# A change to a kernel

A Trainium2 kernel in raw Bass. Each change is traced through the code before it is run; then its result is given, and at the end why.

## The inputs

From the reference program:

~~~python
D_MODEL = 1024
BATCH = 1
SEQ = 512
DEPTH = 2
DEC_BATCH = 1
DEC_SEQ = 64
PAST_LEN = 512
CHUNK = 64
Q_BLOCK = 128
HEAD_DIM = 64
N_HEADS = (3 * D_MODEL // 4) // HEAD_DIM
MIX_WIDTH = N_HEADS * HEAD_DIM
MEM_WIDTH = D_MODEL // 4
N_MEM_HEADS = MEM_WIDTH // HEAD_DIM
N_MEM = 256
D_FF = -(-8 * D_MODEL // (3 * 256)) * 256
N_FOX = (DEPTH + 1) // 2
N_SB = DEPTH // 2
FOX_IN = 3 * MIX_WIDTH + N_HEADS + MEM_WIDTH
SB_IN = 3 * MIX_WIDTH + MEM_WIDTH
EPS = 1e-6
SCALE = HEAD_DIM ** -0.5
kernel_name = "fox_stickbreak_memory_streaming_step"
_drawn_inputs = setup_inputs
def setup_inputs(seed: int = 0) -> dict:
    key = jax.random.key(seed)
    ks = jax.random.split(key, 24)
    nrm = lambda k, shape, s=1.0: jax.random.normal(k, shape, jnp.float32) * s
    return {
        "x_prompt": nrm(ks[0], (BATCH, SEQ, D_MODEL)),
        "x_sample": nrm(ks[1], (DEC_BATCH, DEC_SEQ, D_MODEL)),
        "mem_prompt": nrm(ks[2], (BATCH, N_MEM, D_MODEL)),
        "cache_fox_k": nrm(ks[3], (N_FOX, DEC_BATCH, PAST_LEN, N_HEADS, HEAD_DIM)),
        "cache_fox_v": nrm(ks[4], (N_FOX, DEC_BATCH, PAST_LEN, N_HEADS, HEAD_DIM)),
        "cache_fox_logf": jax.nn.log_sigmoid(2.0 + nrm(ks[5], (N_FOX, DEC_BATCH, PAST_LEN, N_HEADS))),
        "cache_sb_k": nrm(ks[6], (N_SB, DEC_BATCH, PAST_LEN, N_HEADS, HEAD_DIM)),
        "cache_sb_v": nrm(ks[7], (N_SB, DEC_BATCH, PAST_LEN, N_HEADS, HEAD_DIM)),
        "cache_mem_k": nrm(ks[8], (DEPTH, DEC_BATCH, N_MEM, N_MEM_HEADS, HEAD_DIM)),
        "cache_mem_v": nrm(ks[9], (DEPTH, DEC_BATCH, N_MEM, N_MEM_HEADS, HEAD_DIM)),
        "g_mix": 1.0 + nrm(ks[10], (DEPTH, D_MODEL), 0.02),
        "w_in_fox": nrm(ks[11], (N_FOX, D_MODEL, FOX_IN), D_MODEL ** -0.5),
        "b_f": 2.0 + nrm(ks[12], (N_FOX, N_HEADS), 0.5),
        "w_in_sb": nrm(ks[13], (N_SB, D_MODEL, SB_IN), D_MODEL ** -0.5),
        "g_mem": 1.0 + nrm(ks[14], (DEPTH, D_MODEL), 0.02),
        "w_mem_kv": nrm(ks[15], (DEPTH, D_MODEL, 2 * MEM_WIDTH), D_MODEL ** -0.5),
        "w_out": nrm(ks[16], (DEPTH, MIX_WIDTH + MEM_WIDTH, D_MODEL), (MIX_WIDTH + MEM_WIDTH) ** -0.5),
        "g_ffn": 1.0 + nrm(ks[17], (DEPTH, D_MODEL), 0.02),
        "w_gate_up": nrm(ks[18], (DEPTH, D_MODEL, 2 * D_FF), D_MODEL ** -0.5),
        "w_down": nrm(ks[19], (DEPTH, D_FF, D_MODEL), D_FF ** -0.5),
        "g_final": 1.0 + nrm(ks[20], (D_MODEL,), 0.02),
    }
def setup_inputs(seed=0):
    import zlib
    import numpy as np
    out = dict(_drawn_inputs(seed))
    spreads = {}
    factors = {'g_mem': 2.76, 'g_ffn': 2.871, 'g_final': 8.632, 'cache_sb_k': 8.0, 'cache_sb_v': 3.172}
    for name, (base, spread) in spreads.items():
        noise = np.random.default_rng([zlib.crc32(name.encode()), seed]).standard_normal(out[name].shape)
        drawn = base * np.exp(spread * noise) if base else spread * noise
        out[name] = __import__('jax').numpy.asarray(drawn.astype(out[name].dtype))
    for name, factor in factors.items():
        out[name] = (out[name] * factor).astype(out[name].dtype)
    return out
~~~

## The kernel

This version passes the check below. Parts that the changes do not touch are left out, as marked.

~~~python
from contextlib import ExitStack
import concourse.bass as bass
import concourse.mybir as mybir
import numpy as np
from concourse.alu_op_type import AluOpType as ALU
F32 = mybir.dt.float32
F32R = mybir.dt.float32r
BF16 = mybir.dt.bfloat16
ACT = mybir.ActivationFunctionType
AX = mybir.AxisListType.X
P = 128
D_MODEL = 1024
SEQ = 512
DEC = 64
PAST = 512
DEPTH = 2
HD = 64
HEADS = 12
# ... lines 19 to 22 left out
SCALE = HD ** -0.5
BIG = 1e30
TOK = DEC + SEQ
HALF = TOK // 2
KT = D_MODEL // P
FT = D_FF // P
PAIRS = HEADS // 2
MEM_PAIRS = MEM_HEADS // 2
QT = SEQ // P
MB = N_MEM // P
KEYS_S = PAST + DEC
SLAB = KT * P
IN_TILES = 2 + 3 * PAIRS
OUT_TILES = KT
GU_TILES = 2 * FT
CHUNKS = (6, 8, 8)
# ... lines 39 to 45 left out
MKV_TILES = 4
MKV_SLABS = DEPTH * MKV_TILES
LAYER_TILES = IN_TILES + OUT_TILES + GU_TILES
LAYER_SLABS = IN_TILES + OUT_TILES + GU_TILES
ATTNS = MEM_PAIRS + PAIRS
UNITS = 2 * QT + 1
C_ID, C_MEAN, C_FOX, C_FOXS, C_SBN, C_SBNS, C_END = 0, 128, 256, 384, 448, 576, 640
SPARE = range(2, MKV_SLABS)
X_BESIDE = ((), (0,), (1, 2), (3,), (4,), (5,), (6,), (7,))
# ... lines 55 to 58 left out
def build(nc, x_t, mem_t, w_mkv, w_in, w_f, w_out, w_gu, w_dn, gains, b_f, ck, cv, clf, cmk, cmv,
# ... lines 60 to 80 left out
    mask_b = sb("mask_b", [P, 2, P + DEC], BF16)
# ... lines 82 to 89 left out
    qs = [at(f"qs{i}", [P, 2 * DEC]) for i in range(2)]
    kb = [at(f"kb{i}", [P, PAST + TOK]) for i in range(2)]
    vcs = at("vcs", [P, 2, QT, P])
    vs = at("vs", [P, 2, QT, P])
    vc, v = ([t[:, i] for i in range(2)] for t in (vcs, vs))
    vn = [at(f"vn{i}", [P, P]) for i in range(2)]
    vf_z = at("vf_z", [P, DEC + TOK])
    vf = vf_z[:, DEC:]
    pt = [at(f"pt{i}", [P, QT, SEQ]) for i in range(2)]
    pts = at("pts", [P, QT * P + P])
# ... lines 100 to 123 left out
    f_hi = sb("f_hi", [P, PRODUCTS, QT, HALF], F32R)
    f_lo = sb("f_lo", [P, PRODUCTS, QT, HALF], F32R)
# ... lines 126 to 136 left out
    psum = lambda name, shape: ctx.enter_context(nc.psum_tensor(name, shape, F32))
    acc = psum("acc", [P, 2, 2, 512])
    score = psum("score", [P, 2, 512])
    turned = psum("turned", [P, 512])
# ... lines 141 to 165 left out
    qkv_ready = sem("qkv_ready")
    cache_in = [sem(f"cache_in{i}") for i in range(2)]
    cum_in = [sem(f"cum_in{i}") for i in range(2)]
    kv_stored = sem("kv_stored")
# ... lines 170 to 209 left out
    def raw(s, par, cols=SLAB):
# ... lines 211 to 213 left out
    def mem_bank(s):
        return acc[:, s % 2, s // 2 % 2, 0:N_MEM]
    def layer_slab(layer):
        return MKV_SLABS + layer * LAYER_SLABS
    def gu_slab(layer):
        return layer_slab(layer) + IN_TILES + OUT_TILES
    def layer_tile(layer):
        return MKV_SLABS + layer * LAYER_TILES
    LAYER_USE = [2, 8 + ATTNS * UNITS, 12 + 2 * ATTNS * UNITS]
    def attn_use(layer, a):
        return LAYER_USE[layer] + (4 if layer == 0 else 2) + a * UNITS
    MEM_ROUNDS = 2 * QT + 1
# ... lines 226 to 232 stand in the diff
            self.stick = layer == 1 and not mem
            self.pair = None if mem else a - MEM_PAIRS
            self.o_tile = PAIRS + a if mem else a - MEM_PAIRS
            self.unit = (a + layer * ATTNS) * UNITS
            self.use = attn_use(layer, a)
            start = 2 * DEPTH + layer * LAYER_ROUNDS
            self.round = a * MEM_ROUNDS + start if mem else \
                a * PAIR_ROUNDS + (start + MEM_PAIRS * (MEM_ROUNDS - PAIR_ROUNDS))
            self.out = (a + layer * ATTNS) * 2
            self.qkv = layer * IN_TILES + a + 1 if mem else a * 3 + (layer * IN_TILES - 1)
            self.qk = self.qkv if mem else self.qkv - 1
            self.caches = (half + (layer * ATTNS // 2 + 1)) * 32
            self.cums = half * 64
            self.tiles = tiles
# ... lines 247 to 257 stand in the diff
            return (self.par + u) % 2
        def used(self, u):
            return self.use + (u + 1)
        def parts(self, u):
            w = self.width(u)
            if w > 512:
                return [(score[:, self.buf(u), 0:PAST], slice(0, PAST)), (out_ps[:, 0:DEC], slice(PAST, w))]
            return [(score[:, self.buf(u), 0:w], slice(0, w))]
        def width(self, u):
            if u == 2 * QT:
# ... lines 268 to 283 stand in the diff
        for i in range((PAIRS - 2) // 2):
            odd, even = pair(i + 1, 1, 8, i), pair(i + 2, 0, 11, i)
            call(odd, pair(i + 1, 0, 5, i), even)
            call(even, odd, pair(i + 2, 1, 14, i))
        call(last, pair(ATTNS // 2 - 1, 0, 5), None)
    def f_tile(j):
        chunk = max(c for c in range(len(CHUNKS)) if CHUNK0[c] <= j)
        i, odd = divmod(j - CHUNK0[chunk], 2)
        return CHUNK0[chunk] + odd * (CHUNKS[chunk] // 2) + i
    def tail(layer, chunk):
        return (layer * len(CHUNKS) + chunk) * 5
    TAIL = ((5, 4), (3, 2), (6, 5), (4, 3), (7, 6))
# ... lines 296 to 306 left out
    def d_bank(pair, r):
        if r % 2 == 0:
            return score[:, pair % 2, 0:HALF]
        return turned[:, 0:HALF] if r == 3 else out_ps[:, 0:HALF]
    block = ctx.enter_context(nc.Block())
    @block.sync
    def _(sp):
        def slab(s, par, src, cols=SLAB):
# ... lines 315 to 319 left out
        def cache(layer, half, par, mem):
            c = Call(layer, half, par, mem)
# ... lines 322 to 338 left out
            sp.dma_start(vc[par][:, :, :], cv[layer, bass.ds(c.pair, 1)].rearrange("a p (j c) -> (a p) j c", j=QT)) \
# ... lines 340 to 342 left out
        for n in range(2):
            tiles = slice(n * KT // 2, (n + 1) * KT // 2)
            sp.dma_start(m_raw[:, tiles, :], mem_t[:, tiles, :]).then_inc(mem_in[n], 16)
# ... lines 346 to 350 left out
        for s in range(4, MKV_SLABS):
            slab(s, s % 2, w_mkv[1, s % MKV_TILES])
# ... lines 353 to 355 left out
        for layer in range(DEPTH):
# ... lines 357 to 362 left out
            else:
                sp.wait_ge(wlo_made, MKV_SLABS)
# ... lines 365 to 370 left out
            for i in range((PAIRS - 2) // 2):
# ... lines 372 to 378 left out
            with sp.Fori(0, OUT_TILES // 2) as i:
                for j in range(2):
                    slab(i * 2 + (s0 + IN_TILES + j), j,
# ... lines 382 to 384 left out
            def blocks(chunk, m):
                pair, cols = d_pair(layer, chunk, m), CHUNKS[chunk] * HD
                k0 = CHUNK0[chunk] * P
                first, second = slice(k0, k0 + cols), slice(k0 + cols, k0 + 2 * cols)
# ... lines 389 to 391 left out
                sp.dma_start(d_raw[:, 0:2, 0:cols],
                             w_dn[layer, 2 * m:2 * m + 2, :, first].rearrange("a p c -> p a c")).then_inc(d_in[0], 16)
# ... lines 394 to 404 left out
            for chunk, count in enumerate(CHUNKS):
# ... lines 406 to 408 left out
                if chunk == 0:
                    sp.wait_ge(slab_done, gu_slab(layer))
                    sp.wait_ge(kv_stored, 32 * PAIRS * (layer + 1))
# ... lines 412 to 419 left out
        for i, cols in enumerate((slice(HALF, TOK), slice(0, HALF))):
# ... lines 421 to 424 left out
        sp.wait_ge(kv_stored, 32 * DEPTH * PAIRS)
        sp.wait_ge(mem_stored, 16 * MKV_SLABS)
        sp.wait_ge(lf_stored, 16)
    @block.gpsimd
    def _(pool):
        def low(s, par, cols=SLAB):
# ... lines 431 to 440 left out
        def zero_rows(layer):
            tiles = [vf_z[:, 0:DEC]]
            for par in range(2):
                tiles += [qs[par][HD:P, 0:DEC], qs[par][0:HD, DEC:]]
                if layer:
                    tiles += [qz[HD:P, par, 0, :], qz[0:HD, par, 1, :]]
            for n, tile in enumerate(tiles):
# ... lines 448 to 451 left out
        pool.wait_ge(wlo_made, MKV_SLABS)
        low(MKV_SLABS, 0)
# ... lines 454 to 458 left out
        for layer in range(DEPTH):
# ... lines 460 to 465 left out
            with pool.Fori(1, IN_TILES // 2) as i:
                for j in range(2):
                    low(i * 2 + (s0 + j), j)
            for m in range(OUT_TILES):
                if m == 2:
                    pool.wait_ge(wlo_made, s0 + IN_TILES + 3)
                else:
                    low(s0 + IN_TILES + m, m % 2)
# ... lines 474 to 478 left out
            def sums(chunk, m):
# ... lines 480 to 482 left out
                def first():
# ... lines 484 to 501 left out
                return first, second, third, fourth
            for chunk, count in enumerate(CHUNKS):
                ahead = 2 * (CHUNK0[chunk] + count)
                nxt = [t for t in range(ahead, ahead + 2) if t < GU_TILES or layer < DEPTH - 1]
                first, second, third, fourth = sums(chunk, 0)
                for t in range(2 * CHUNK0[chunk] + 2, ahead):
                    if t == ahead - 1:
                        first()
# ... lines 510 to 528 left out
    def _(pe):
        def passes(par, k, hi, lo, tpar, first, last):
# ... lines 531 to 533 left out
            for n, (w, a) in enumerate(parts):
                for h, (c0, c1) in enumerate(cuts):
                    mm = pe.matmul(acc[:, tpar, h, 0:c1 - c0], w[par][:, k * P:(k + 1) * P], a[:, c0:c1],
                                   start=first and n == 0, stop=last and n == 2)
# ... lines 538 to 541 left out
        def product(s, t, par, tpar, hi, lo, kts=KT, k0=0, first=True, last=True, before=None):
            begin(s, t)
            for k in range(kts):
                if before is not None:
                    before(k0 + k)
                mm = passes(par, k, hi[:, k0 + k, :], lo[:, k0 + k, :], tpar,
                            first and k == 0, last and k == kts - 1)
            mm.then_inc(slab_done, 1)
        def norm_sum(norm, use):
            pe.wait_ge(sq_added, (KT - 1) * (norm + 1))
            pe.wait_ge(score_free, use)
            for h in range(2):
                pe.matmul(score[:, h, 0:HALF], mean, sumsq[:, h * HALF:(h + 1) * HALF],
                          start=True, stop=True).then_inc(score_ready, 1)
        def turn_mem(s):
            n = 2 * (s // MKV_TILES) + s % 2
            pe.wait_ge(mem_kv, s + 1)
            at_least(pe, turned_free, n)
            for j in range(MB):
                mm = pe.transpose(turned[:, j * P:(j + 1) * P], mvt[:, n, j * P:(j + 1) * P], ident)
            mm.then_inc(turned_ready, 1)
        for s in range(MKV_SLABS):
            layer = s // MKV_TILES
            pe.wait_ge(wlo_made, s + 1)
            at_least(pe, acc_free, s + 1 - MEM_RING)
            for k in range(KT):
                pe.wait_ge(m_lo_made, KT * layer + k + 1)
                cols = slice(k * P, (k + 1) * P)
                for n, (w, a) in enumerate(((w_hi, m_hi), (w_hi, m_lo), (w_lo, m_hi))):
                    mm = pe.matmul(mem_bank(s), w[s % 2][:, cols], a[layer][:, k, :],
                                   start=k == 0 and n == 0, stop=k == KT - 1 and n == 2)
            mm.then_inc(slab_done, 1)
            if s == 1:
                pe.wait_ge(const_in, 16)
                for k in range(KT):
# ... lines 577 to 584 stand in the diff
            return pe.matmul(out[:, out.shape[-1] - width:], ident_b[:, :], mask, start=False, stop=True)
        def scores(c, i):
            if i == 0:
                pe.wait_ge(qkv_ready, c.qk)
            pe.wait_ge(score_free, c.use + 2 * i)
            keys, own = (mk[:, c.layer, c.par, :], 0) if c.mem else (kb[c.par], KEYS_S)
            cols = slice(DEC + i * P, DEC + (i + 1) * P)
            outs = [score[:, c.buf(2 * i + hd), 0:c.width(2 * i)] for hd in range(2)]
            for hd in range(2):
                rows = slice(hd * HD, (hd + 1) * HD)
                mm = pe.matmul(outs[hd], q[c.par][rows, cols], keys[rows, own:own + c.width(2 * i)],
                               start=True, stop=c.mem)
# ... lines 597 to 601 left out
        def scores_one(c, u):
            i, hd = divmod(u, 2)
            if u == 0:
                pe.wait_ge(qkv_ready, c.qk)
            pe.wait_ge(score_free, c.use + u - 1)
            out = score[:, c.buf(u), 0:c.width(u)]
            pe.matmul(out, qz[:, c.par, hd, DEC + i * P:DEC + (i + 1) * P], kb[c.par][:, KEYS_S:KEYS_S + c.width(u)],
                      start=True, stop=False)
            mask_on(c, u, out).then_inc(score_ready, 1)
        def scores_sample(c):
# ... lines 612 to 614 left out
            pe.wait_ge(score_free, c.use + (2 * QT - 1))
            parts = c.parts(2 * QT)
            for n, (out, cols) in enumerate(parts):
                mm = pe.matmul(out, qs[c.par][:, :], kb[c.par][:, cols],
                               start=True, stop=c.mem or n < len(parts) - 1)
            if not c.mem:
                mm = mask_on(c, 2 * QT, parts[-1][0])
            mm.then_inc(score_ready, 1)
        def turn_blocks(n, tile, blocks, beside=None):
            pe.wait_ge(turned_free, n)
            for j in range(blocks):
                mm = pe.transpose(turned[:, j * P:(j + 1) * P], tile[:, j * P:(j + 1) * P], ident)
            if beside is not None:
                mm = pe.transpose(turned[:, blocks * P:(blocks + 1) * P], beside, ident)
            mm.then_inc(turned_ready, 1)
# ... lines 630 to 636 stand in the diff
                            work_b[:, c.buf(2 * QT), KEYS_S - P:KEYS_S], 1)
        def values(c):
            pe.wait_ge(turned_free, c.turned_round(2 * QT - 1) + 1)
            if not c.mem:
                pe.wait_ge(score_free, c.used(2 * QT))
            at_least(pe, out_free, c.out)
            count = MB if c.mem else QT
            for j in range(count):
                c0 = 0 if c.mem else j * P
                for hd in range(2):
                    rows, cols = slice(hd * HD, (hd + 1) * HD), slice(j * P + hd * HD, j * P + (hd + 1) * HD)
                    val = mv[:, c.layer, c.par, cols] if c.mem else v[c.par][:, j, rows]
# ... lines 649 to 651 left out
        def values_sample(c):
            pe.wait_ge(turned_free, c.turned_round(2 * QT) + (1 if c.mem else 2))
            if not c.last:
                pe.wait_ge(out_free, c.out + 1)
            count = MB if c.mem else QT
            for j in range(count):
                mm = pe.matmul(c.sample_out(), vc[c.par][:, j, :], pts[:, j * P:(j + 1) * P],
                               start=(j == 0), stop=(c.mem and j == count - 1))
            if not c.mem:
                mm = pe.matmul(c.sample_out(), vn[c.par][:, :], pts[:, QT * P:],
                               start=False, stop=True)
            mm.then_inc(out_ready, 1)
        def attention(c, prev, nxt):
# ... lines 665 to 671 stand in the diff
                    if c.tiles[n][1] == "o":
                        row = (PAIRS, PAIRS + 1, 0, 1, 2, 3, 4)[k]
                        if row == 4:
                            pe.wait_ge(out_free, c.out)
                        passes(slot, row, o_hi[:, row, :], o_lo[:, row, :], slot, k == 0, False)
                    else:
                        mm = passes(slot, k, xg_hi[:, k, :], xg_lo[:, k, :], slot, k == 0, k == KT - 1)
                        if k == KT - 1:
                            mm.then_inc(slab_done, 1)
                done[0] += pieces
            if prev is None:
# ... lines 683 to 690 stand in the diff
                    turn_rest(prev)
# ... lines 692 to 700 stand in the diff
                    scores_sample(c)
                elif u > 6 and nxt is not None and nxt.stick:
                    scores_one(nxt, u - 7)
                elif u == 7 and nxt is not None:
                    scores(nxt, 0)
                elif c.stick and u < 6:
                    scores_one(c, u + 2)
                elif not c.stick and u in (0, 2, 4):
                    scores(c, u // 2 + 1)
            if nxt is None:
                fill(2)
                turn(c, 2 * QT)
                fill(1)
                values(c)
                turn_rest(c)
                fill(1)
                values_sample(c)
                fill(1)
                pe.wait_ge(out_free, c.out + 2)
                for n in range(2):
                    passes(n, PAIRS - 1, o_hi[:, PAIRS - 1, :], o_lo[:, PAIRS - 1, :], n, False, True) \
                        .then_inc(slab_done, 1)
                    if n == 0:
                        fill(2)
        for layer in range(DEPTH):
            s0, t0 = layer_slab(layer), layer_tile(layer)
# ... lines 727 to 734 stand in the diff
                for h in range(2):
                    for k in range(KT):
                        parts = ((wf_hi, xg_hi), (wf_hi, xg_lo), (wf_lo, xg_hi))
                        for n, (w, a) in enumerate(parts):
                            mm = pe.matmul(score[0:HEADS, h, 0:HALF], w[:, k * HEADS:(k + 1) * HEADS],
                                           a[:, k, h * HALF:(h + 1) * HALF],
                                           start=(k == 0 and n == 0), stop=(k == KT - 1 and n == 2))
                    mm.then_inc(score_ready, 1)
            product(s0 + 1, t0 + 1, 1, 1, xg_hi, xg_lo)
            pe.wait_ge(zeroed, (5, 14)[layer])
            pe.wait_ge(masks_made, 1)
            calls(pe, layer, attention)
            so, to = s0 + IN_TILES, t0 + IN_TILES
# ... lines 748 to 753 left out
            norm_sum(2 * layer + 1, attn_use(layer, ATTNS))
            for j in range(1, 4):
                product(sg + j, tg + j, j % 2, j % 2, xg_hi, xg_lo)
            def mean_of(h, squares, first, last):
                bank = turned if h else score[:, 0, :]
                return pe.matmul(bank[:, 0:HALF], mean, squares[:, h * HALF:(h + 1) * HALF], start=first, stop=last,
                                 skip_group_check=True)
            def down(chunk, m):
                pair, kts = d_pair(layer, chunk, m), CHUNKS[chunk] // 2
                for r in range(PRODUCTS):
# ... lines 764 to 779 left out
                    for k in range(kts):
# ... lines 781 to 785 left out
                        for q, (w, a) in enumerate(((hi, f_hi), (hi, f_lo), (lo, f_hi))):
# ... lines 787 to 789 left out
            for chunk, count in enumerate(CHUNKS):
                first, last = max(1, CHUNK0[chunk] // 2), (CHUNK0[chunk] + count) // 2
                with pe.Fori(first, last) as i:
                    for j in range(4):
                        product(i * 4 + (sg + j), i * 4 + (tg + j), j % 2, j % 2, xg_hi, xg_lo)
                if chunk == 0:
                    pe.wait_ge(score_free, attn_use(layer, ATTNS) + 2)
# ... lines 797 to 807 left out
    def _(act):
        def high(s, par, cols=SLAB):
# ... lines 810 to 814 left out
            act.activation(w_hi[par][:, 0:cols], raw(s, par, cols), ACT.Copy).then_inc(whi_made, 1)
        def factor(use, mem=False):
# ... lines 817 to 822 left out
        def split_x(norm, m, g):
            if norm % 2:
                act.wait_ge(x_new, KT * (norm // 2) + m + 1)
            elif norm:
                last = d_pair(norm // 2 - 1, len(CHUNKS) - 1, m // 2)
                act.wait_ge(x_added, last * PRODUCTS + 6 + m % 2)
            if g is not None:
                act.activation(xg_hi[:, m, :], x[:, m, :], ACT.Copy,
                               scale=gain[:, g * KT + m:g * KT + m + 1]).then_inc(xhi_made, 1)
            if m > 2:
                act.wait_ge(sq_added, (KT - 1) * norm + m - 2)
            square = sumsq[:, :] if m == 0 else work_c[:, m % 2, :]
            act.activation(square, x[:, m, :], ACT.Square).then_inc(sq_made, 1)
        def split_mem(layer):
            for k in range(KT):
# ... lines 838 to 840 left out
                act.activation(m_hi[layer][:, k, :], m_raw[:, k, :], ACT.Copy, scale=gain[:, c:c + 1]) \
# ... lines 842 to 847 left out
        for n in range(2):
            tiles = slice(n * KT // 2, (n + 1) * KT // 2)
            act.activation(m_sq[:, tiles, :], m_raw[:, tiles, :], ACT.Square).then_inc(m_sq_made, 1)
            high(2 + n, n)
        split_mem(1)
        act.wait_ge(eps_set, 1)
        factor(0, True)
        act.wait_ge(x_in, 16)
        def copy_mem(s):
            n = 2 * (s // MKV_TILES) + s % 2
            act.wait_ge(turned_ready, n + 1)
            act.activation(mv[:, s // MKV_TILES, s % 2, :], turned[:, 0:N_MEM], ACT.Copy) \
# ... lines 860 to 874 stand in the diff
        act.wait_ge(const_in, 16)
# ... lines 876 to 882 stand in the diff
            for z, cols in c.parts(u):
                act.activation(work_c[:, b, cols], z, ACT.Abs)
            act.drain()
            flat = work_c[:, b, 0:w]
            act.activation(flat, flat, ACT.Exp, scale=-1.0)
            act.drain()
            act.activation(flat, flat, ACT.Ln, bias=1.0).then_inc(soft_ready, 1)
        def exponential(c, u):
            b, w = c.buf(u), c.width(u)
            act.wait_ge(exp_in, c.unit + (u + 1))
            if c.stick:
                act.activation(work_b[:, b, 0:w], work_a[:, b, 0:w], ACT.Exp).then_inc(probs_ready, 1)
            else:
                act.activation(work_b[:, b, 0:w], work_a[:, b, 0:w], ACT.Exp, bias=least[:, b:b + 1],
                               scale=-1.0, accum_out=total[:, b:b + 1]).then_inc(exp_out, 1)
        def copy_round(n, out, src):
            act.wait_ge(turned_ready, n + 1)
            act.activation(out, src, ACT.Copy).then_inc(turned_free, 1)
        def copy_turned(c, u):
# ... lines 902 to 916 stand in the diff
            if n == 0:
                act.activation(o_hi[:, tile, DEC:], out_ps[:, :].rearrange("p (a c) -> p a c", a=1),
                               ACT.Copy).then_inc(out_hi, 1)
                return
            for hd in range(2):
                rows = slice(hd * HD, (hd + 1) * HD)
                src = c.sample_out()[rows, hd * DEC:(hd + 1) * DEC]
                last = act.activation(o_hi[rows, tile, 0:DEC], src.rearrange("p (a c) -> p a c", a=1), ACT.Copy)
            last.then_inc(out_hi, 1)
        def attention(c, prev, nxt):
# ... lines 927 to 932 stand in the diff
                    softplus(nxt, 0)
                exponential(c, u)
                if u == 0 and prev is not None:
# ... lines 936 to 943 stand in the diff
                    out_high(prev, 1)
                if u in c.starts:
# ... lines 946 to 952 stand in the diff
                        .then_inc(kv_stored, 16)
                    act.dma_start(v_o[c.layer, pair].rearrange("a p c -> (a p) c"), vf[:, :]) \
                        .then_inc(kv_stored, 16)
            if nxt is None:
                copy_turned(c, 2 * QT)
                out_high(c, 0)
                out_high(c, 1)
        for layer in range(DEPTH):
            s0 = layer_slab(layer)
            high(s0 + 2, 0)
            factor(LAYER_USE[layer])
# ... lines 964 to 974 left out
            if layer == 0:
                act.wait_ge(mem_stored, 16 * MKV_SLABS)
            calls(act, layer, attention)
            for m in range(OUT_TILES):
                if m < OUT_TILES - 1:
                    high(s0 + IN_TILES + m + 2, m % 2)
                split_x(2 * layer + 1, m, 4 + layer)
            high(s0 + IN_TILES + OUT_TILES + 1, 1)
            sg = gu_slab(layer)
            def gate_up(j):
# ... lines 985 to 988 left out
                if j == 0:
                    factor(attn_use(layer, ATTNS))
# ... lines 991 to 993 left out
                i, odd = divmod(j - CHUNK0[chunk], 2)
# ... lines 995 to 1002 left out
                act.activation(f_hi[:, own, i, :], src, ACT.Copy).then_inc(fhi_made, 1)
            def tail_high(chunk, b):
                src, own = TAIL[b]
                act.wait_ge(tail_new, tail(layer, chunk) + b + 1)
                act.activation(f_hi[:, own, CHUNKS[chunk] // 2 - 1, :], f_new[:, src, :], ACT.Copy)                     .then_inc(tail_hi, 1)
            def d_high(chunk, p):
                m, r = divmod(p, PRODUCTS)
# ... lines 1010 to 1021 left out
                if copy is not None:
                    act.activation(copy[:, 0:cols], d_weight(pair, r)[:, 0:cols], ACT.Copy)
                act.activation(d_hi[:, n % RING, 0:cols], d_weight(pair, r)[:, 0:cols], ACT.Copy) \
                    .then_inc(dhi_made, 1)
            def split_new(m):
                split_x(2 * layer + 2, m, 1 if layer == 0 else None)
# ... lines 1028 to 1034 left out
            act.wait_ge(kv_stored, 32 * PAIRS * (layer + 1))
            for chunk, count in enumerate(CHUNKS):
# ... lines 1037 to 1045 left out
                for p in range(CHUNK_PRODUCTS):
# ... lines 1047 to 1052 left out
                    m, r = divmod(p, PRODUCTS)
# ... lines 1054 to 1062 left out
        for i, h in enumerate((1, 0)):
            out = rstd[:, h * HALF:(h + 1) * HALF]
            act.wait_ge(score_ready, LAYER_USE[DEPTH] + i + 1)
            act.activation(out, (turned if h else score[:, 0, :])[:, 0:HALF], ACT.Ln, bias=eps[:, :])
# ... lines 1067 to 1069 left out
    def _(dve):
        def x_low(norm, m, g):
            dve.wait_ge(xhi_made, KT * norm + m + 1)
            dve.scalar_tensor_tensor(out=xg_lo[:, m, :], in0=x[:, m, :],
                                     scalar=gain[:, g * KT + m:g * KT + m + 1],
                                     in1=xg_hi[:, m, :].bitcast(F32), op0=ALU.mult,
                                     op1=ALU.subtract).then_inc(xlo_made, 1)
# ... lines 1077 to 1089 left out
        low(0)
        dve.wait_ge(gain_in, 16)
        mem_low(0, range(KT))
        for s in range(1, MEM_RING):
            low(s)
        mem_low(1, range(KT))
        dve.wait_ge(rstd_made, 1)
        for s in range(MKV_SLABS):
            layer, c = divmod(s, MKV_TILES)
            dve.wait_ge(slab_done, s + 1)
            out = mk[:, layer, c, :] if c < 2 else mvt[:, 2 * layer + c - 2, :]
            dve.tensor_tensor(out, mem_bank(s), rstd[:, 0:N_MEM], ALU.mult) \
# ... lines 1102 to 1111 stand in the diff
                src = acc[rows, tpar, :, 0:HALF]
                if scale is None:
                    last = dve.tensor_tensor(halves(out), src, halves(rstd[rows, :]), ALU.mult)
                else:
                    last = dve.scalar_tensor_tensor(out=halves(out), in0=src, scalar=scale,
                                                    in1=halves(rstd[rows, :]), op0=ALU.mult, op1=ALU.mult)
            return last
        def queries(slab, tpar, par, scale, stick=False):
            dve.wait_ge(slab_done, slab + 1)
            if stick:
                dve.wait_ge(zeroed, 14)
            for hd in range(2):
                rows, cols = slice(hd * HD, (hd + 1) * HD), slice(hd * DEC, (hd + 1) * DEC)
                dve.scalar_tensor_tensor(out=qs[par][rows, cols], in0=acc[rows, tpar, 0, 0:DEC], scalar=scale,
                                         in1=rstd[rows, 0:DEC], op0=ALU.mult, op1=ALU.mult)
# ... lines 1127 to 1130 left out
        def front(c, u):
            b, w, sample = c.buf(u), c.width(u), u == 2 * QT
            i, hd = divmod(u, 2)
            wide = work_a[:, b, 0:w]
            if c.stick:
                dve.wait_ge(probs_ready, c.unit + (u - 1))
                whole = score[:, b, 0:w] if w <= 512 else wide
                dve.wait_ge(soft_ready, c.pair * UNITS + (u + 1))
# ... lines 1139 to 1146 left out
                for z, cols in c.parts(u):
                    last = dve.tensor_tensor(work_a[:, b, cols], z, work_c[:, b, cols], ALU.subtract)
                last.then_inc(exp_in, 1)
# ... lines 1150 to 1157 left out
            for n, (z, cols) in enumerate(c.parts(u)):
                if n:
                    dve.drain()
                last = dve.tensor_tensor_reduce(work_a[:, b, cols], z, gate_k[:, cols], 1.0, lowest if n else 3e38,
                                                ALU.add, ALU.min, lowest)
            last.then_inc(exp_in, 1)
# ... lines 1164 to 1172 left out
        def out_low(c, n):
            dve.wait_ge(out_hi, c.out + (n + 1))
            tile = bass.ds(c.o_tile, 1)
            if n == 0:
                dve.tensor_tensor(o_lo[:, tile, DEC:], out_ps[:, :].rearrange("p (a c) -> p a c", a=1),
                                  o_hi[:, tile, DEC:].bitcast(F32), ALU.subtract).then_inc(out_free, 1)
                return
            for hd in range(2):
                rows = slice(hd * HD, (hd + 1) * HD)
                src = c.sample_out()[rows, hd * DEC:(hd + 1) * DEC]
                last = dve.tensor_tensor(o_lo[rows, tile, 0:DEC], src.rearrange("p (a c) -> p a c", a=1),
                                         o_hi[rows, tile, 0:DEC].bitcast(F32), ALU.subtract)
            last.then_inc(out_free, 1)
        def fill_out(c, n):
            (t, what), slab = c.tiles[n], c.slabs[n]
            par = 0 if c.mem else 1 - c.par
            if what == "q":
                last = queries(slab, t % 2, par, -SCALE if c.layer == 0 else SCALE, c.layer == 1)
            elif what == "k":
# ... lines 1192 to 1198 stand in the diff
            last.then_inc(qkv_ready, 1)
            dve.drain()
            dve.sem_inc(acc_free, 1)
        def attention(c, prev, nxt):
            if prev is None:
                front(c, 0)
            for u in range(UNITS):
                early = u + 1 == UNITS and nxt is not None and nxt.stick and not c.stick
                if early:
                    normalize(c, u)
                if u + 1 < UNITS:
                    front(c, u + 1)
                elif nxt is not None:
                    front(nxt, 0)
                if not c.stick and not early:
# ... lines 1214 to 1220 stand in the diff
                out_low(c, 1)
        for layer in range(DEPTH):
            s0 = layer_slab(layer)
            dve.wait_ge(rstd_made, 2 * layer + 2)
            queries(s0, 0, 0, -SCALE).then_inc(qkv_ready, 1)
            dve.drain()
            dve.sem_inc(acc_free, 1)
            if layer == 0:
                y = work_a[0:HEADS, 0, :]
                dve.wait_ge(score_ready, LAYER_USE[layer] + 4)
                dve.tensor_tensor(halves(y), score[0:HEADS, :, 0:HALF], halves(rstd[0:HEADS, :]), ALU.mult)
                dve.drain()
# ... lines 1233 to 1240 left out
                for c0, c1 in ((0, KEYS_S), (KEYS_S, PAST + TOK)):
                    last = dve.tensor_tensor_scan(cum[:, c0:c1], lf[:, c0:c1], lf[:, c0:c1], 0.0,
                                                  ALU.add, ALU.bypass)
                last.then_inc(cum_made, 1)
            queries(s0 + 1, 1, 1, -SCALE).then_inc(qkv_ready, 1)
# ... lines 1246 to 1254 left out
            for m in range(OUT_TILES):
                residual(s0 + IN_TILES + m, m)
                if m == 0:
                    low(s0 + IN_TILES + 2)
                x_low(2 * layer + 1, m, 4 + layer)
            sg = gu_slab(layer)
            dve.wait_ge(rstd_made, 2 * layer + 3)
            def gate_up(j):
                n = layer * FT + 1
                chunk = max(c for c in range(len(CHUNKS)) if CHUNK0[c] <= j)
                i, odd = divmod(j - CHUNK0[chunk], 2)
# ... lines 1266 to 1307 left out
            def d_low(chunk, p):
                m, r = divmod(p, PRODUCTS)
# ... lines 1310 to 1316 left out
            def d_add(chunk, p):
                m, r = divmod(p, PRODUCTS)
# ... lines 1319 to 1323 left out
            dve.wait_ge(kv_stored, 32 * PAIRS * (layer + 1))
            for chunk, count in enumerate(CHUNKS):
# ... lines 1326 to 1331 left out
                for p in range(CHUNK_PRODUCTS):
                    m, r = divmod(p, PRODUCTS)
# ... lines 1334 to 1346 left out
                    if chunk == len(CHUNKS) - 1 and layer < DEPTH - 1 and m and r in (2, 5):
                        x_low(2 * layer + 2, 2 * m - 2 + r // 5, 1)
                if chunk == len(CHUNKS) - 1 and layer < DEPTH - 1:
                    for n in range(KT - 2, KT):
                        x_low(2 * layer + 2, n, 1)
        for i, cols in enumerate((slice(HALF, TOK), slice(0, HALF))):
# ... lines 1353 to 1364 left out
def _consts():
    q, k = np.arange(P)[:, None], np.arange(P)[None, :]
    qs, ks = np.arange(P)[:, None] % DEC, np.arange(DEC)[None, :]
# ... lines 1368 to 1371 left out
    out[:, C_FOXS:C_FOXS + DEC] = np.where(ks > qs, BIG, 0.0)
    out[:, C_SBN:C_SBN + P] = np.where(k >= q, -BIG, 0.0)
    out[:, C_SBNS:C_SBNS + DEC] = np.where(ks >= qs, -BIG, 0.0)
    return out
def kernel(x_prompt, x_sample, mem_prompt, cache_fox_k, cache_fox_v, cache_fox_logf, cache_sb_k,
# ... lines 1377 to 1383 left out
    for p in range(PAIRS):
# ... lines 1385 to 1415 left out
    outs = {
        "y_t": (P, KT, TOK),
        "k_o": (DEPTH, PAIRS, P, TOK),
        "v_o": (DEPTH, PAIRS, P, TOK),
# ... lines 1420 to 1435 left out
    sample, prompt = slice(0, DEC), slice(DEC, TOK)
# ... lines 1437 to 1443 left out
~~~

## The check

Each version is built for the chip and then run in the instruction-level simulator with its race detector on. The run must end, and the outputs must be finite and agree with the reference within bounds. A version can fail by a data race, a semaphore race, a deadlock, NaN or inf, wrong values, a read of memory that it has not written, or a refusal by the build. The simulator fills memory that was never written with NaN and refuses most reads of bytes that still belong to an earlier tile.

## Change 1, to the kernel above

~~~diff
--- before.py
+++ after.py
@@ -226,7 +226,8 @@
     PAIR_ROUNDS = 1 + 2 * QT + 2
     LAYER_ROUNDS = MEM_PAIRS * MEM_ROUNDS + PAIRS * PAIR_ROUNDS
     class Call:
-        def __init__(self, layer, half, par, mem=False, tiles=(), spread=(0,) * UNITS, fill=0, last=False):
+        def __init__(self, layer, half, par, mem=False, tiles=(), spread=(0,) * UNITS, fill=0, last=False, counts=None,
+                     offset=0):
             self.layer, self.par, self.mem = layer, par, mem
             self.a = a = half * 2 + par
             self.last = isinstance(a, int) and a == ATTNS - 1
@@ -247,11 +248,16 @@
             self.slabs = [fill * 6 + (layer_slab(layer) + t) for t, _ in tiles]
             self.nums = [fill * 6 + (layer_tile(layer) + t) for t, _ in tiles]
             self.spread = spread
-            self.late = (2, 2, 1, 3) if last else (3, 4, 2, 5)
+            self.late = (3, 3, 1, 4) if last else (3, 4, 2, 5)
+            self.counts = counts or (KT,) * len(tiles)
+            self.offset = offset
             beside = [u for u, n in enumerate(spread) for _ in range(n)]
-            self.per = len(beside) // len(tiles) if tiles else 0
-            self.starts = [beside[self.per * n] for n in range(len(tiles))] if beside else []
-            self.ends = [beside[self.per * n + self.per - 1] for n in range(len(tiles))] if beside else []
+            self.first = [sum(self.counts[:n]) for n in range(len(tiles))]
+            self.starts = [beside[g] if n or not offset else None for n, g in enumerate(self.first)] if beside else []
+            self.ends = [beside[g + self.counts[n] - 1] if tiles[n][1] != "o" and
+                         self.counts[n] + (0 if n else offset) == KT else None
+                         for n, g in enumerate(self.first)] if beside else []
+            self.turn_v, self.turn_vn = (4, 4) if last else (0, 0)
         def sample_out(self):
             return score[:, 0, 0:P] if self.last else out_ps[:, 0:P]
         def buf(self, u):
@@ -268,16 +274,21 @@
                 return N_MEM if self.mem else KEYS_S
             return N_MEM if self.mem else (u // 2 + 1) * P
         def turned_round(self, u):
-            return self.round + (u if self.mem else u + 1)
+            return self.round + (u if self.mem or u < self.turn_v - 1 else u + 1)
+        def values_round(self):
+            return self.round + max(0, self.turn_v - 1)
     def calls(eng, layer, call):
         def pair(half, par, t, fill=0):
+            if t == 11 and fill == (PAIRS - 2) // 2 - 1:
+                return Call(layer, half, par, False, [(t + c, "qkv"[c]) for c in range(3)],
+                            (2, 2, 2, 3, 3, 2, 2, 1, 2) if layer else (2, 3, 3, 3, 2, 3, 1, 1, 1), fill, counts=(KT, KT, 3))
             return Call(layer, half, par, False, [(t + c, "qkv"[c]) for c in range(3)],
                         (2, 2, 2, 3, 3, 3, 3, 3, 3) if layer else (2, 3, 3, 3, 2, 3, 2, 3, 3), fill)
         mem0 = Call(layer, 0, 0, True, [(2, "k")], (1,) * 8 + (0,))
         mem1 = Call(layer, 0, 1, True, [(3, "q"), (4, "v")], (2,) * 7 + (1, 1))
         pair0 = pair(1, 0, 5)
-        last = Call(layer, ATTNS // 2 - 1, 1, False, [(IN_TILES, "o"), (IN_TILES + 1, "o")],
-                    (0, 1, 2, 1, 1, 0, 0, 1, 1) + (1,) * 7, last=True)
+        last = Call(layer, ATTNS // 2 - 1, 1, False, [(IN_TILES - 1, "v"), (IN_TILES, "o"), (IN_TILES + 1, "o")],
+                    (2, 2, 1, 1, 3, 1, 1, 1, 0) + (1,) * 7, last=True, counts=(5, 7, 7), offset=3)
         call(mem0, None, mem1)
         call(mem1, mem0, pair0)
         call(pair0, mem1, pair(1, 1, 8))
@@ -577,8 +588,8 @@
                     pe.wait_ge(m_sq_made, 1 + 2 * k // KT)
                     mm = pe.matmul(score[:, 0, 0:N_MEM], mean, m_sq[:, k, :], start=k == 0, stop=k == KT - 1)
                 mm.then_inc(score_ready, 2)
-            if s and (s - 1) % MKV_TILES >= 2:
-                turn_mem(s - 1)
+            if s in (5, 6):
+                turn_mem(s - 3)
         def mask_on(c, u, out):
             mask = mask_b[:, int(c.stick), P:] if u == 2 * QT else mask_b[:, int(c.stick), 0:P]
             width = mask.shape[-1]
@@ -630,7 +641,7 @@
         def turn(c, u):
             pe.wait_ge(probs_ready, c.unit + (u + 1))
             turn_blocks(c.turned_round(u), work_b[:, c.buf(u), :], c.width(u) // P,
-                        vf_z[:, 0:P] if u == 0 and not c.mem else None)
+                        vf_z[:, 0:P] if u == c.turn_vn and not c.mem else None)
         def turn_rest(c):
             if not c.mem:
                 turn_blocks(c.turned_round(2 * QT) + 1,
@@ -665,7 +676,8 @@
             done = [0]
             def fill(pieces):
                 for g in range(done[0], done[0] + pieces):
-                    n, k = divmod(g, c.per)
+                    n = max(i for i, g0 in enumerate(c.first) if g0 <= g)
+                    k = g - c.first[n] + (0 if n else c.offset)
                     slot = c.tiles[n][0] % 2
                     if k == 0:
                         begin(c.slabs[n], c.nums[n])
@@ -683,8 +695,11 @@
                 scores(c, 0)
             for u in range(UNITS):
                 pieces = c.spread[u]
-                half = pieces // 2 if u == 0 or c.last or c.mem else 0
+                half = 2 if c.last and u == c.turn_v else pieces // 2 if u == 0 or c.last or c.mem else 0
                 fill(pieces - half)
+                if c.last and u == c.turn_v:
+                    pe.wait_ge(qkv_ready, c.qkv)
+                    turn_blocks(c.values_round(), vf[:, DEC:], QT)
                 if u == 0 and prev is not None:
                     turn(prev, 2 * QT)
                     values(prev)
@@ -692,9 +707,9 @@
                 if prev is not None and u == c.late[0]:
                     values_sample(prev)
                 fill(half)
-                if u == 0 and not c.mem:
+                if u == c.turn_v and not c.mem and not c.last:
                     pe.wait_ge(qkv_ready, c.qkv)
-                    turn_blocks(c.round, vf[:, DEC:], QT)
+                    turn_blocks(c.values_round(), vf[:, DEC:], QT)
                 if u:
                     turn(c, u - 1)
                 if u == 6:
@@ -727,8 +742,10 @@
             product(s0, t0, 0, 0, xg_hi, xg_lo,
                     before=lambda k: pe.wait_ge(xlo_made, KT * 2 * layer + k + 1))
             if layer == 0:
+                turn_mem(MKV_SLABS - 2)
+            norm_sum(2 * layer, LAYER_USE[layer])
+            if layer == 0:
                 turn_mem(MKV_SLABS - 1)
-            norm_sum(2 * layer, LAYER_USE[layer])
             if layer == 0:
                 pe.wait_ge(wf_lo_made, 1)
                 pe.wait_ge(score_free, LAYER_USE[layer] + 2)
@@ -860,15 +877,15 @@
                 .then_inc(turned_free, 1)
         for s in range(MKV_SLABS):
             layer, c = divmod(s, MKV_TILES)
+            for m in X_BESIDE[s]:
+                split_x(0, m, 0)
             if 1 <= s < MKV_SLABS - 1:
                 high(s + 3, (s + 1) % 2)
-            for m in X_BESIDE[s]:
-                split_x(0, m, 0)
             act.wait_ge(mem_kv, s + 1)
             source = mk[:, layer, c, :] if c < 2 else mvt[:, 2 * layer + c - 2, :]
             act.dma_start((mk_o if c < 2 else mv_o)[layer, c % 2], source).then_inc(mem_stored, 16)
-            if s and (s - 1) % MKV_TILES >= 2:
-                copy_mem(s - 1)
+            if s >= MKV_SLABS - 2:
+                copy_mem(s - MKV_TILES)
             if s == 6:
                 act.wait_ge(wf_in, 32)
                 act.activation(wf_hi[:, :], wf_raw[:, :], ACT.Copy).then_inc(wf_hi_made, 1)
@@ -876,7 +893,8 @@
         act.activation(ident_b[:, :], ident, ACT.Copy)
         act.activation(mask_b[:, :, :].rearrange("p a c -> p (a c)"), cst[:, C_FOX:C_END], ACT.Copy) \
             .then_inc(masks_made, 1)
-        copy_mem(MKV_SLABS - 1)
+        for s in range(MKV_SLABS - 2, MKV_SLABS):
+            copy_mem(s)
         def softplus(c, u):
             b, w = c.buf(u), c.width(u)
             act.wait_ge(score_ready, c.used(u))
@@ -902,15 +920,17 @@
             n = c.width(u) // P
             if u < 2 * QT:
                 i, hd = divmod(u, 2)
-                if u == 0 and not c.mem:
+                if u == c.turn_vn and not c.mem:
                     act.wait_ge(turned_ready, c.turned_round(u) + 1)
-                    act.activation(vn[c.par][:, :], turned[:, P:2 * P], ACT.Copy)
+                    act.activation(vn[c.par][:, :], turned[:, n * P:(n + 1) * P], ACT.Copy)
                 copy_round(c.turned_round(u), pt[hd][:, 0:n, i * P:(i + 1) * P],
                            turned[:, 0:n * P].rearrange("p (j q) -> p j q", j=n))
                 return
             copy_round(c.turned_round(u), pts[:, 0:n * P], turned[:, 0:n * P])
             if not c.mem:
                 copy_round(c.turned_round(u) + 1, pts[:, QT * P:], turned[:, 0:P])
+        def copy_values(c):
+            copy_round(c.values_round(), v[c.par][:, :, :], turned[:, :].rearrange("p (j c) -> p j c", j=QT))
         def out_high(c, n):
             act.wait_ge(out_ready, c.out + (n + 1))
             tile = bass.ds(c.o_tile, 1)
@@ -927,6 +947,8 @@
             if prev is None and c.stick:
                 softplus(c, 0)
             for u in range(UNITS):
+                if c.last and u == c.turn_v:
+                    copy_values(c)
                 if c.stick and u + 1 < UNITS:
                     softplus(c, u + 1)
                 if u + 1 == UNITS and nxt is not None and nxt.stick:
@@ -936,8 +958,8 @@
                     copy_turned(prev, 2 * QT)
                 if u == 1 and prev is not None:
                     out_high(prev, 0)
-                if u == 0 and not c.mem:
-                    copy_round(c.round, v[c.par][:, :, :], turned[:, :].rearrange("p (j c) -> p j c", j=QT))
+                if u == c.turn_v and not c.mem and not c.last:
+                    copy_values(c)
                 if u:
                     copy_turned(c, u - 1)
                 if prev is not None and u == c.late[1]:
@@ -946,7 +968,7 @@
                     n = c.starts.index(u)
                     if c.tiles[n][0] != IN_TILES + 1:
                         high(c.slabs[n] + 1, (c.tiles[n][0] + 1) % 2)
-                if u == 1 and not c.mem:
+                if u == max(1, c.turn_v) and not c.mem:
                     act.wait_ge(qkv_ready, c.qkv)
                     pair = bass.ds(c.pair, 1)
                     act.dma_start(k_o[c.layer, pair].rearrange("a p c -> (a p) c"), kb[c.par][:, PAST:]) \
@@ -1102,10 +1124,10 @@
                 .then_inc(mem_kv, 1)
             dve.drain()
             dve.sem_inc(acc_free, 1)
+            for m in X_BESIDE[s]:
+                x_low(0, m, 0)
             if 1 <= s < MKV_SLABS - 3:
                 low(s + 3)
-            for m in X_BESIDE[s]:
-                x_low(0, m, 0)
         def tile_out(slab, tpar, outs):
             dve.wait_ge(slab_done, slab + 1)
             for out, rows, scale in outs:
@@ -1192,7 +1214,7 @@
                 last = tile_out(slab, t % 2, [(kb[par][:, PAST:], slice(0, P), None)])
             else:
                 if not c.mem:
-                    dve.wait_ge(kv_stored, (c.a + (c.layer * PAIRS - 1)) * 32)
+                    dve.wait_ge(kv_stored, (c.a + (c.layer * PAIRS - (2 if c.last else 1))) * 32)
                 else:
                     at_least(dve, kv_stored, c.layer * PAIRS * 32)
                 last = tile_out(slab, t % 2, [(vf[:, :], slice(0, P), None)])
@@ -1214,7 +1236,7 @@
                     normalize(c, u)
                 if prev is not None and u in c.late[2:]:
                     out_low(prev, c.late[2:].index(u))
-                if u in c.ends and c.tiles[0][1] != "o":
+                if u in c.ends:
                     fill_out(c, c.ends.index(u))
             if nxt is None:
                 out_low(c, 0)
~~~

### Trace

1. The hunks, in order.
- Call: new `counts`, `offset`, `first`, `starts`, `ends`, `turn_v`, `turn_vn`; `late` for the last call becomes (3,3,1,4).
- calls: the pair before the last carries counts (8,8,3). The last call carries tiles 19 "v", 20 "o", 21 "o" with counts (5,7,7), offset 3.
- PE memory loop: `turn_mem(s - 3)` at s in (5,6).
- `turn`, `fill`, PE attention: moved transposes of `vf` into PSUM `turned`.
- PE layer start: `turn_mem(6)` after `product(s0...)`, `turn_mem(7)` after `norm_sum`.
- ACT memory loop: `split_x` goes before `high`; `copy_mem(s - 4)` runs at s 6 and 7, with copies of 6 and 7 after the loop.
- ACT attention: `copy_values`, the `vn` copy and the kv stores move.
- DVE: `x_low` goes before `low`; the `kv_stored` target and the `ends` test change.

2. Do the split counts cover tile 19? ATTNS=8, UNITS=9, KT=8, IN_TILES=20. For the pair with fill=1, t=11, the tiles are 17, 18, 19. Spread sums are 2+3+3+3+2+3+1+1+1=19 and 2+2+2+3+3+2+2+1+2=19, equal to 8+8+3. The last call has `first`=[0,5,12] and 12 pieces in its units. Then 2+1+1+1+2=7 follow, 19 in all. For g=0, k=3, and for g=4, k=7, so tile 19 resumes at pass 3 and increments `slab_done` at pass 7. `begin` runs once, at k=0 in the pair before. Even slot work in between goes to slot 0, so acc slot 1 keeps its sum. This closes.

3. `starts` for the last call is [None,3,9] and `ends` is [2,None,None]. At u=3 ACT issues `high` for slab 21 into slot 1, after tile 19 ended in PE unit 2. At u=2 DVE runs `fill_out` for "v". In the pair before, tile 19 starts at u=6 (layer 0) or u=7 (layer 1), and that is where `high` for slab 20 goes. Each slab is still split once.

4. Is `vf` free when DVE writes tile 19's result? `(c.a + (c.layer * PAIRS - 2)) * 32` with a=7, layer 0 gives 160, five pairs stored, pairs 0 to 4. Pair 5's store waits for `qkv_ready` 20, which that same write produces, so its increments cannot satisfy the wait. The target is right.

5. Rounds of `turned` in the last call: PE turns u=0,1,2 as rounds 0,1,2. At unit 4 it turns `vf` as `values_round()` = round+3, then u=3 as round 4. ACT copies u=2 at its u=3, then `copy_values` at the top of u=4, then u=3. The orders match. `vn` goes with u=4, width 3 blocks, so columns 3P to 4P, exactly 512 fp32, one bank. The `vf` reads come after `pe.wait_ge(qkv_ready, c.qkv)`.

6. `late`: PE runs `values_sample(prev)` in unit 3, ACT `out_high(prev, 1)` at u=3, DVE `out_low(prev, 1)` at u=4. Row 4 is needed by g=11, in unit 7, behind `pe.wait_ge(out_free, c.out)`. No cycle appears here.

7. Memory loop on PE. `turn_mem` has n=0,1,2,3 for slabs 2,3,6,7 and waits `at_least(pe, turned_free, n)`.
- s=5: slab 5 matmuls, `slab_done` 6, then `turn_mem(2)`, n=0: nothing to wait for; `turned_ready` 1.
- s=6: slab 6 matmuls, `slab_done` 7, then `turn_mem(3)`, n=1: needs `turned_free` 1.
- s=7: slab 7 matmuls, `slab_done` 8, issued only after `turn_mem(3)`.

8. Who gives `turned_free` 1? The first `copy_mem`, which is `copy_mem(s - MKV_TILES)` under `s >= MKV_SLABS - 2`, so `copy_mem(2)` in ACT's iteration s=6. Ahead of it in that iteration stands `high(s + 3, (s + 1) % 2)`, since 1 <= 6 < 7: `high(9, 1)`.

9. Can `high(9, 1)` finish before PE reaches slab 7? It writes `w_hi[1]`. Slab 7 is read through `w[s % 2]`, that is `w_hi[1]`. Its own write is `high(7, 1)` at ACT s=4, and slab 9 replaces it. PE must have read slab 7 first, which `slab_done` 8 shows. The body of `high` is partly left out, lines 810 to 814, so its wait is not printed. Without one, the same call at s=6 in the passing code would be free to overwrite a weight slab before PE's read. With one, ACT stops at `slab_done` 8.

10. The circle with that guard: ACT at s=6 waits for slab 7. PE cannot start slab 7 because `turn_mem(3)` waits for `turned_free` 1. That increment belongs to `copy_mem(2)`, behind `high(9, 1)` on ACT. Each engine takes its stream in order; the Trainium skill says ScalarE is strict FIFO, and that TensorE's matmuls keep program order with only weight loads pulled ahead. A semaphore wait in the stream is not overtaken either way.

11. Why the old order held: the turns were at s=3,4,7. `turn_mem(3)` at PE s=4 needed `copy_mem(2)` at ACT s=3, behind `high(6, 0)`, which needs slab 4 done, `slab_done` 5. PE had issued slab 4 before that turn. At s=7, `turn_mem(6)` needs `turned_free` 2 from `copy_mem(3)` at ACT s=4, behind `high(7, 1)` and slab 5, again already issued. The change delays the copy by three trips but the turn by two, which spends that margin.

12. Could another increment of `turned_free` come in time? The printed ones are in `copy_mem` and `copy_round`, and `copy_round` runs only in attention. DVE's `x_low`/`low` swap at s ≤ 4 adds no release of it. None opens the circle.

13. Remaining: `turn_mem(6)` and `turn_mem(7)` at the layer start need `turned_free` 2 and 3, from copies that depend on the same stalled ACT stream. The attention changes closed in steps 2 to 6. The stall in the memory prologue is met first and does not depend on timing. The alternative, an unguarded `high`, would be a race, but then the version before would carry that race too. The forecast is a deadlock between PE at s=6 and ACT at s=6.

Verdict before the run: it deadlocks (chance of passing: 4 in 100).

### Result

The version deadlocked.

~~~text
DeadlockException: Deadlock detected!
simulate(): machine quiescent with 12 timeline(s) still parked — deadlock:
  Core 0: PE waits for ACT, ACT waits for PE.
  The program has branches, so an instruction said to be still to come may never run.
  Core 0: PE is stuck at I-1632 (Matmult, kernel.py:572): turned_free (Sem126) is 0 and must be >= 1. ACT I-9654 (Activation, kernel.py:876) would add 1, but comes 2 instructions after I-9650, where ACT is stuck; 171 more instructions would add to it.
  Core 0: ACT is stuck at I-9650 (Activation, kernel.py:832): slab_done (Sem117) is 7 and must be >= 8. PE I-1667 (Matmult, kernel.py:582) would add 1, but comes 26 instructions after I-1632, where PE is stuck; 80 more instructions would add to it.
  Core 0: DVE is stuck at I-12278 (TensorTensor, kernel.py:1123): slab_done (Sem117) is 7 and must be >= 8. PE I-1667 (Matmult, kernel.py:582) would add 1, but comes 26 instructions after I-1632, where PE is stuck; 80 more instructions would add to it.
  Core 0: SP is stuck at I-80 (DMACopy, kernel
~~~

## Trying a fix

Steps 7 to 10 found it: PE's I-1632 is `turn_mem(3)` at s=6, with `turned_free` 0 of 1; ACT's I-9650 is `high(9, 1)`, with `slab_done` 7 of 8. The repair places PE's turns in trips 6 and 7, matching `copy_mem`, so slab 7 precedes the blocking turn.

~~~diff
--- before.py
+++ after.py
@@ -589,6 +589,6 @@
                     mm = pe.matmul(score[:, 0, 0:N_MEM], mean, m_sq[:, k, :], start=k == 0, stop=k == KT - 1)
                 mm.then_inc(score_ready, 2)
-            if s in (5, 6):
-                turn_mem(s - 3)
+            if s >= MKV_SLABS - 2:
+                turn_mem(s - MKV_TILES)
         def mask_on(c, u, out):
             mask = mask_b[:, int(c.stick), P:] if u == 2 * QT else mask_b[:, int(c.stick), 0:P]
~~~

At s=6 `turn_mem(2)` waits for no copy, so PE reaches slab 7 and `slab_done` 8 releases `high(9, 1)`. `copy_mem(2)` then frees `turn_mem(3)`, and `copy_mem(3)` at s=7 supplies the count 2 for `turn_mem(6)`. Turn and copy order stay 2, 3, 6, 7, with the same counts and no extra space. The remaining risk is the moved attention work, which the first run never reached and which rests partly on left-out waits. Chance of passing: 77 in 100.

The patched version passed the check.

The patched version passed, which confirms that the circle is gone and bears out the moved attention work in simulation; it was not run on a chip. The patch cures the fault without a new wait. It gives up one trip on PE: the turns of slabs 2 and 3 come at s=6 and 7 instead of 5 and 6. The change's other hunks remain, though none was tested alone.

## Why change 1 failed

The rule comes from the code and the message: a release that a wait needs must not stand behind another wait that needs work which the engine awaiting the release does only after its own wait. Before the change, each `high` ahead of a copy needed from PE only a slab that PE had issued before the turn that waited for that copy; this takes the left-out wait in `high` to have, for every slab, the form that the message shows for slab 9. A chip would hang too (not run), since each engine has its own ordered instruction stream and the awaited increments stand behind the blocked instructions.

The trace in hindsight. The trace's forecast was right, by the true cause: steps 8 to 10 decided it, and step 11 recounts the lost margin correctly. One side remark supposes something that is not there: step 2, "Even slot work in between goes to slot 0". Tile 19's passes 0 to 2 are the last pieces of the pair before, and passes 3 to 7 are the first five of the last call, so no product work lies in between. Step 9 rested on the left-out wait in `high`, which the message settled. No second fault showed, and the patched version keeps the attention changes that steps 2 to 6 closed.

To carry over. When a release, or the use that waits for it, is moved, list every wait that stands ahead of the release in its engine's stream, those of earlier trips included. Check that each one can be met, directly or through other engines, without the waiting engine first passing the use that the release allows.
